# A change to a kernel

A Trainium2 kernel in Tile. Each change is traced through the code before it is run; then its result is given, and at the end why.

## The inputs

From the reference program:

~~~python
D_MODEL = 1024
BATCH = 1
SEQ = 1024
DEPTH = 2
CHUNK = 64
Q_BLOCK = 128
ROPE_THETA = 500000.0
NORM_EPS = 1e-6
N_MIXERS = 2
DA_HEADS = 8
DA_HEAD_DIM = D_MODEL // (2 * DA_HEADS)
DA_ROT = DA_HEAD_DIM // 4
MLA_HEADS = 16
MLA_Q_RANK = 384
MLA_KV_RANK = 256
MLA_NOPE = 64
MLA_ROPE = 32
MLA_V = 64
FFN_HIDDEN = 2816
CONV_WIDTH = 3
N_DA_LAYERS = (DEPTH + N_MIXERS - 1) // N_MIXERS
N_MLA_LAYERS = DEPTH // N_MIXERS
kernel_name = "hybrid_diffattn_mla_convffn"
_drawn_inputs = setup_inputs
def setup_inputs(seed: int = 0) -> dict:
    key = jax.random.key(seed)
    ks = jax.random.split(key, 24)
    f32 = jnp.float32
    def nrm(k, shape, scale):
        return jax.random.normal(k, shape, f32) * scale
    def gain(k, shape):
        return 1.0 + 0.01 * jax.random.normal(k, shape, f32)
    mla_in = MLA_Q_RANK + MLA_KV_RANK + MLA_ROPE
    return {
        "x": jax.random.normal(ks[0], (BATCH, SEQ, D_MODEL), f32),
        "attn_norm_g": gain(ks[1], (DEPTH, D_MODEL)),
        "ffn_norm_g": gain(ks[2], (DEPTH, D_MODEL)),
        "da_w_qkv": nrm(ks[3], (N_DA_LAYERS, D_MODEL, 3 * D_MODEL), D_MODEL ** -0.5),
        "da_lam_q1": nrm(ks[4], (N_DA_LAYERS, DA_HEAD_DIM), 0.1),
        "da_lam_k1": nrm(ks[5], (N_DA_LAYERS, DA_HEAD_DIM), 0.1),
        "da_lam_q2": nrm(ks[6], (N_DA_LAYERS, DA_HEAD_DIM), 0.1),
        "da_lam_k2": nrm(ks[7], (N_DA_LAYERS, DA_HEAD_DIM), 0.1),
        "da_subln_g": gain(ks[8], (N_DA_LAYERS, 2 * DA_HEAD_DIM)),
        "da_w_o": nrm(ks[9], (N_DA_LAYERS, D_MODEL, D_MODEL), D_MODEL ** -0.5),
        "mla_w_in": nrm(ks[10], (N_MLA_LAYERS, D_MODEL, mla_in), D_MODEL ** -0.5),
        "mla_q_norm_g": gain(ks[11], (N_MLA_LAYERS, MLA_Q_RANK)),
        "mla_kv_norm_g": gain(ks[12], (N_MLA_LAYERS, MLA_KV_RANK)),
        "mla_w_uq": nrm(ks[13], (N_MLA_LAYERS, MLA_Q_RANK, MLA_HEADS * (MLA_NOPE + MLA_ROPE)), MLA_Q_RANK ** -0.5),
        "mla_w_ukv": nrm(ks[14], (N_MLA_LAYERS, MLA_KV_RANK, MLA_HEADS * (MLA_NOPE + MLA_V)), MLA_KV_RANK ** -0.5),
        "mla_w_o": nrm(ks[15], (N_MLA_LAYERS, MLA_HEADS * MLA_V, D_MODEL), (MLA_HEADS * MLA_V) ** -0.5),
        "ffn_w_up": nrm(ks[16], (DEPTH, D_MODEL, 2 * FFN_HIDDEN), D_MODEL ** -0.5),
        "ffn_conv_w": nrm(ks[17], (DEPTH, CONV_WIDTH, 2 * FFN_HIDDEN), CONV_WIDTH ** -0.5),
        "ffn_conv_b": nrm(ks[18], (DEPTH, 2 * FFN_HIDDEN), 0.01),
        "ffn_w_down": nrm(ks[19], (DEPTH, FFN_HIDDEN, D_MODEL), FFN_HIDDEN ** -0.5),
        "final_norm_g": gain(ks[20], (D_MODEL,)),
    }
def setup_inputs(seed=0):
    import zlib
    import numpy as np
    out = dict(_drawn_inputs(seed))
    spreads = {}
    factors = {'attn_norm_g': 3.952,
     'ffn_norm_g': 6.366,
     'da_subln_g': 7.177,
     'mla_q_norm_g': 8.0,
     'mla_kv_norm_g': 21.677,
     'ffn_conv_b': 6.612,
     'final_norm_g': 34.883}
    for name, (base, spread) in spreads.items():
        noise = np.random.default_rng([zlib.crc32(name.encode()), seed]).standard_normal(out[name].shape)
        drawn = base * np.exp(spread * noise) if base else spread * noise
        out[name] = __import__('jax').numpy.asarray(drawn.astype(out[name].dtype))
    for name, factor in factors.items():
        out[name] = (out[name] * factor).astype(out[name].dtype)
    return out
~~~

## The kernel

This version passes the check below. Parts that the changes do not touch are left out, as marked.

~~~python
from contextlib import ExitStack
from types import SimpleNamespace
import numpy as np
import concourse.bass as bass
import concourse.tile as tile
from concourse import mybir
from concourse.masks import make_identity
F32 = mybir.dt.float32
F32R = mybir.dt.float32r
AF = mybir.ActivationFunctionType
ALU = mybir.AluOpType
AX = mybir.AxisListType
PSUM = bass.MemoryType.PSUM
DRAM = bass.MemoryType.DRAM
P = 128
S = 1024
D = 1024
NT = S // P
KD = D // P
EPS = 1e-6
NEG = -3.0e38
DA_HEADS = 8
DA_ROT = 16
LAMBDA_INIT = 0.8 - 0.6 * float(np.exp(-0.3 * 0))
MLA_HEADS = 16
# ... lines 26 to 31 left out
def blocks(n, step=512):
    return [(a, min(step, n - a)) for a in range(0, n, step)]
class Ring:
    def __init__(self, k, *places):
        self.k, self.places, self.n = k, places, 0
    def __call__(self, shape, dt=F32):
        place = self.places[self.n % len(self.places)]
        self.n += 1
        return self.k.at(place, shape, dt)
class Trunk:
# ... lines 42 to 47 left out
        self.ps = pool("ps", space=PSUM)
        self.dr = pool("dr", space=DRAM)
        self.n = 0
        for kind, count, size in (("s", 14, 2048), ("u", 16, 1024), ("h", 14, 512)):
# ... lines 52 to 56 left out
    def t(self, pool, tag, shape, bufs, dt=F32):
        return pool.tile(shape, dt, tag=tag, bufs=bufs, name=self.name(tag))
    def at(self, place, shape, dt=F32):
# ... lines 60 to 73 left out
    def stat(self, w=1):
        return self.t(self.sm, f"st{w}", [P, w], 16)
    def big(self):
        return self.t(self.ps, "S", [P, 1024], 2)
    def bank(self, tag="b"):
        return self.t(self.ps, tag, [P, 512], 1 if tag == "u" else 3)
    def mm3(self, out, lh, ll, rh, rl, first, last, onto=False):
        mm = self.nc.tensor.matmul
        mm(out, lh, rl, start=first, stop=False, skip_group_check=onto)
        mm(out, lh, rh, start=False, stop=False, skip_group_check=onto)
        mm(out, ll, rh, start=False, stop=last, skip_group_check=onto)
    def hi(self, out, src, eng=None):
        if eng is self.nc.vector:
            eng.tensor_copy(out, src)
        else:
            self.nc.scalar.copy(out, src)
    def lo(self, out, src, hi, eng=None):
        (eng or self.nc.vector).tensor_sub(out, src, hi.bitcast(F32))
    def fetch(self, src, w):
        raw = self.raw([P, w])
        self.nc.sync.dma_start(raw, src)
        return raw
    def split(self, place, raw, eng=None):
        w = self.at(place, [P, 2, raw.shape[-1]], F32R)
        self.hi(w[:, 0, :], raw)
        self.lo(w[:, 1, :], raw, w[:, 0, :], eng or self.nc.gpsimd)
        return w[:, 0, :], w[:, 1, :]
    def scale(self, x, s, eng):
        if eng == "A":
            self.nc.scalar.mul(x, x, s)
        else:
            self.nc.gpsimd.tensor_mul(x, x, s.to_broadcast(list(x.shape)))
# ... lines 106 to 109 left out
        self.nc.scalar.activation(junk, x, AF.Square, accum_out=s)
# ... lines 111 to 122 left out
        nc.scalar.activation(v, x, AF.Identity, bias=self.eps, scale=scale)
        nc.scalar.activation(t, v, AF.Ln)
        nc.scalar.activation(r, t, AF.Exp, scale=-0.5)
# ... lines 126 to 128 left out
    def turn_blocks(self, src, dst):
        n = src.shape[-1] // P
        ps = self.bank()
# ... lines 132 to 136 left out
    def spin(self, n):
        ps = self.bank("u")
# ... lines 139 to 147 left out
        self.ident = c("ident", [P, P])
        make_identity(nc, self.ident)
        self.row = self.at("u13", [8, P])
# ... lines 151 to 180 left out
    def rope(self, ring, acc, cos, sin, half_rot, rows=P):
# ... lines 182 to 184 left out
        nc.vector.stream_shuffle(sw[:rows], acc[:rows], swap)
        nc.vector.tensor_mul(r[:rows], acc[:rows], cos[:rows])
# ... lines 187 to 189 left out
    def turn(self, ring, p, probs):
        out = []
        for g in range(p + 1):
            ps = self.bank()
            which = [(0, 0), (0, 1), (1, 0), (1, 1)] if g < p else [(0, 0), (0, 1), (1, 1)]
            for j, (kb, t) in enumerate(which):
                k = (2 * g + kb) * P
                self.nc.tensor.transpose(ps[:, j * P : (j + 1) * P], probs[t][:, k : k + P], self.ident)
            m = len(which) * P
            x = ring([P, 2, 512], F32R)
            h, l = x[:, 0, :], x[:, 1, :]
            self.hi(h[:, :m], ps[:, :m])
            self.lo(l[:, :m], ps[:, :m], h[:, :m])
            out.append((h, l))
        return out
    @staticmethod
    def key_blocks(p, pt):
        for kb in range(2 * p + 2):
            last = kb == 2 * p + 1
            w = P if last else 2 * P
            yield kb, [x[:, (kb % 2) * 256 : (kb % 2) * 256 + w] for x in pt[kb // 2]], 2 * P - w
    @staticmethod
    def run(gen, n=None):
        while gen and (n is None or n > 0):
            try:
                next(gen[0])
            except StopIteration:
                gen.pop(0)
# ... lines 218 to 254 stand in the diff
        "S0 Vm' O'' Vs' M0a L0' U0 Vp' Wh M0b E0a E0b Va' A0' I0 U1 N2''' H1' L1' Vka' Wl N3''' Vkc' Us Um C0 S1 M1b M1a E1b A1' E1a Vkd' Up +U0 Vkb' Ua I1 Uqa Uqd C1 Uqf Uqe O' X0",
        "S0 U1 X1' Uqb' M0b T2' T0' Q2'' Q1'' M0a Uc T1' H0' H1' H2' L0' L2' Uqc' L1' Q3'' E0b +U0 A0' E0a I0 Ut S1 C0 X0 M1a +U1 +Wh M1b Uh A1' E1a F'' +Us Ul E1b I1 R1'' C1 +Um A2'",
    )
    DA_SECOND = "S0 I1' Vc' Ukd' H2'' M0 L2'' A1'' C0' X0' H3'' E0b L3'' U0 A2'' E0a Wh Vt' N3'''' A3'' O'' Wl' Q2'' C1' I0 X1' U1 C0 S1 X0 Us Vh' Q1'' T0' H0' Q3'' Up F'' Um M1 Ua Wl R1'' Vl' E1b V0 E1a L0' I1 A0' Uqa R2'' R3'' Uqd Uqe Uqb C1 X1 N1'' Uqc V1 T1 T0 Uqf H0"
    DA_END = (
        "O'' d0 Up X1' S1 S0 V0 R2''' Ua R3''' M1 d1 b0 b1 M0 c0 T0' V1 E1b N1''' T2' H0' L0' E1a c1 Uka +S1 d2 Vc E0a N2''' b2 Ukb E0b N3''' T1' +U0 T3' H2' H1' +M1 I1 +U1 I0 c2 +E1b +E1a L2' L1' d3 +Us A0' +Um C1 C0 H3'",
        "S0 M0 A1'' Up Ukc' b3 E0a L3'' Ua A2'' X0' A3'' Uqa Ukd' Uqc I1 O'' X1' Q1'' Q2'' Q3'' Uqb Uqd T0' H0' Uqf F'' E0b L0' Uqe g0 c3",
        "S0 h0 M0a I0' l0 C1' C0' R1''' E0a R2''' M0b g1 A0'' Y0 E0b X1' X0' S1 R3''' h1 g2 T0' N1''' O'' y0 M1b N2''' Vt'' H0' T1' E1b Z0 M1a Vh'' E1a L0' z0 H1' l1 Vl'' L1'",
        "S0 I1' A0'' h2 C1' I0' A1'' Y1 C0' O'' M0a X1' X0' y1 g3 T0' Q1'' M0b E0a T2' H0' N3'''' T1' H1' E0b L0' I0 l2 C0 Z1 Q2'' L1' z1 H2' h3",
        "S1' M1b' E1b' Y2 M1a' g4 Q3''' A0'' L2'' y2 E1a' A1'' F''' I1' Z2 C1' X0' R1''' R2''' l3 X1' R3''' T0' g5 z2 N1''' A2'' Y3 H0' O'' h4 L0' y3 T1' l4",
        "A0'' T2'' H2'' H1'' Z3 L1'' A1'' T3'' N2'''' L2'' H3'' Y4 A2'' h5 L3'' N3'''' g6 A3'' O'' Q1'' l5 z3 Q2'' Z4 g7 f h6 Q3'' Y5 z4 F'' R1'' R2'' l6 Z5",
        "b4 h7 Y6 R3''' b5 l7 z5 c5 b6 N1''' b7 Y7 c4 Z6 Z7 N2''' N3''' c6 z6 c7 z7",
    )
    def da_steps(self, attend, units, prepare, n, extra):
        E = mybir.EngineType
        steps, first = [], n - 4
        with self.tc.manual_schedule(engines={E.PE, E.DVE, E.Activation, E.Pool}):
            for t in range(-1, first + len(self.DA_END)):
                while len(steps) < min(n, t + 2):
                    x = len(steps)
                    steps.append(attend(x))
                    steps[x].parts.update(prepare(x))
                    for name, u in zip("UV", units(x)):
                        steps[x].parts.update({name + part: f for part, f in u.items()})
                row = self.DA_SECOND if t == 1 else self.DA_SCORE[t % 4] if t < first else self.DA_END[t - first]
                for name in row.split():
                    step = t - name.count("'") + name.count("+")
                    name = name.strip("+'")
                    if name in extra:
                        extra.pop(name)()
                    elif 0 <= step < n:
                        steps[step](name)
        assert not extra and not any(s.parts for s in steps)
    def diff_attention(self, o_d, project):
# ... lines 289 to 291 left out
        self.raw = self.ring(*self.cut("s13"))
        self.w = self.ring("s8", "s9", "s10", "s11")
        R = SimpleNamespace(
            k=self.ring("u0", "u1", "u2"), qh=self.ring("u3", "u4"), v=self.ring("u5", "u6", "u7"),
            P=self.ring("u8", "u9", "u10", "u11", "u12"), pT=self.ring("u13", "u14", "u15"),
            o=self.ring("h2", "h3"), fin=self.ring("h4", "h5", "h6", "h7"),
            rope=self.ring("h8", "h9", "h10", "h11"),
        )
        R.ql = [[self.at(place, [P, 512], F32R) for place in pair] for pair in (("h0", "h1"), ("h12", "h13"))]
# ... lines 301 to 303 left out
        heads = [dict(q=[None, None], k=[None, None], v=[None, None]) for _ in range(DA_HEADS)]
        raws = {}
        def fetch_w(h, which):
            if h < DA_HEADS:
                raws[h, which] = self.fetch(a["da_wqkv"][h, which], D)
        def split_w(h, which):
# ... lines 310 to 312 left out
            def high():
                st.raw = raws.pop((h, which))
                st.w = self.w([P, 2, D], F32R)
                heads[h]["w", which] = st.w[:, 0, :], st.w[:, 1, :]
                self.hi(st.w[:, 0, :], st.raw)
            def low():
                self.lo(st.w[:, 1, :], st.raw, st.w[:, 0, :], nc.gpsimd)
                fetch_w(*{1: (h, 2), 0: (h + 1, 1), 2: (h + 1, 0)}[which])
            return dict(Wh=high, Wl=low)
        def unit(h, which, half):
            hd = heads[h]
# ... lines 324 to 341 left out
        def turn(i, kg):
            ps = part_of[i, kg] = self.bank()
            for k in range(4):
                nc.tensor.transpose(ps[:, k * P : (k + 1) * P], x[i][:, (4 * kg + k) * P : (4 * kg + k + 1) * P], self.ident)
        def parts(i, kg):
            s = slice((i % 4) * P, (i % 4 + 1) * P)
            return part_of[i, kg].rearrange("p (k s) -> p k s", s=P), [H[part][i // 4][kg][:, :, s] for part in range(2)]
        def high(i):
            for kg in range(2):
                src, (hi, lo) = parts(i, kg)
                self.hi(hi, src)
        def low(i):
            for kg in range(2):
                src, (hi, lo) = parts(i, kg)
                self.lo(lo, src, hi)
# ... lines 357 to 359 left out
        def w_high(which):
            raw = raws[0, which]
# ... lines 362 to 368 left out
        def piece(which, part, ks=range(KD)):
# ... lines 370 to 372 left out
            for k in ks:
                wh, wl = (w[:, k * P : (k + 1) * P] for w in heads[0]["w", which])
# ... lines 375 to 387 left out
        raws[0, 2] = self.at("u14", [P, D])
# ... lines 389 to 484 left out
        def prepare(t):
            h, p = divmod(t, 4)
            parts = split_w(h + 1, (1, 0, 2)[p]) if p < 3 else {}
            if t == 0:
                fetch_w(1, 0)
            return parts
        def units(t):
            h, p = divmod(t, 4)
            todo = [[(h, 1, 1), (h, 2, 1)], [(h, 0, 1), (h + 1, 1, 0)], [(h + 1, 0, 0)], [(h + 1, 2, 0)]][p]
            return [unit(*u) for u in todo if u[0] < DA_HEADS]
# ... lines 495 to 497 left out
        acc = self.bank("u")
# ... lines 499 to 507 left out
        st = SimpleNamespace()
        lo, up = slice(0, 64), slice(64, 128)
        s = slice(half * 512, (half + 1) * 512)
        def products(ks):
            if ks[0] == 0:
                st.acc = self.bank("u")
            for k in ks:
                wh, wl = (w[:, k * P : (k + 1) * P] for w in W())
                rh, rl = (H[part][half][k // 4][:, k % 4, :] for part in range(2))
                self.mm3(st.acc, wh, wl, rh, rl, k == 0, k == KD - 1)
        def copy():
            st.v = R.rope([P, 512])
            nc.scalar.copy(st.v, st.acc)
        def turn():
            st.ps = self.bank()
            for k in range(4):
                nc.tensor.transpose(st.ps[:, k * P : (k + 1) * P], st.v[:, k * P : (k + 1) * P], self.ident)
        def turned(low):
            if low:
                self.lo(hd["v"][half][:, 1, :], st.ps, hd["v"][half][:, 0, :])
            else:
                hd["v"][half] = R.v([P, 2, 512], F32R)
                self.hi(hd["v"][half][:, 0, :], st.ps)
# ... lines 531 to 556 left out
        parts = {"0": lambda: products(range(0, 4)), "1": lambda: products(range(4, 8))}
# ... lines 558 to 579 left out
        lo, up = slice(0, 64), slice(64, 128)
# ... lines 581 to 609 left out
        nc, half = self.nc, KD // 2
        tiles = [i for pair in self.PAIRS for i in pair]
        raws, todo, halves = {}, {}, []
# ... lines 613 to 618 left out
        def high(i):
            w = self.at(places[i], [P, 2, D], F32R)
            W.append((w[:, 0, :], w[:, 1, :]))
            self.hi(W[i][0], raws[i])
        def low(i):
            self.lo(W[i][1], raws.pop(i), W[i][0], nc.vector if i % 2 or i >= half else nc.gpsimd)
# ... lines 625 to 629 left out
        def split(n):
            st = todo[n]
            if n < 2:
                halves.append(os[n]([P, 2, 512], F32R))
            st.oh, st.ol = (halves[n % 2][:, part].rearrange("p (k s) -> p k s", s=P) for part in range(2))
            self.hi(st.oh, st.o)
# ... lines 636 to 645 left out
        def add(n, b):
            x = X[tiles[n]]
            if n < 4:
                x = x[:, b : b + 512]
            nc.vector.tensor_add(x, x, todo[n].y)
# ... lines 651 to 671 left out
    def project_first(self, W, o_d, os, x_src, at, early, more):
        nc = self.nc
        X = [None] * NT
# ... lines 675 to 695 left out
        first, rest = slice(0, 512), slice(512, 1024)
        ks = range(4, 8)
        tiles = [i for pair in self.PAIRS for i in pair]
        T, raws, ys, banks, tmp, r, ends = {}, {}, {}, {}, {}, {}, {}
# ... lines 700 to 707 left out
        def turn(i, which=3):
            names = ("B11", "B21") if i < 4 else ("B12", "B22")
            for name, cols in list(zip(names, (first, rest)))[which == 2 : which]:
                ps = banks[name, i % 4] = self.bank("u" if name == "B22" else "b")
                x = normed(i, cols)
                for k in range(4):
                    nc.tensor.transpose(ps[:, k * P : (k + 1) * P], x[:, k * P : (k + 1) * P], self.ident)
# ... lines 715 to 720 left out
        def high(name, q):
            self.hi(dst(name, q, 0), source(name, q))
        def low(name, q, eng=dve):
            self.lo(dst(name, q, 1), source(name, q), dst(name, q, 0), eng)
        def copy(q):
            tmp["B12", q] = sums([P, 512])
            nc.scalar.copy(tmp["B12", q], banks["B12", q])
# ... lines 728 to 739 left out
        def add(i, y, cols=slice(0, D)):
            x, to = X[i]
            dve.tensor_add(to[:, cols], x[:, cols], y[:, cols])
# ... lines 743 to 807 left out
        last, st = ys[NT - 1], SimpleNamespace()
# ... lines 809 to 862 left out
    def up(self, layer, pl, g_d, follow):
        nc, a = self.nc, self.a
        add = nc.vector.tensor_add
        ring, sums, tmp, self.raw = self.ring(*pl.w), self.ring(*pl.sums), self.ring(*pl.tmp), self.ring(*pl.raw)
        order = lambda n: (self.ORDER if n >= 7 else self.ORDER0)[n % 7]
        first, rest = slice(0, 512), slice(512, 1024)
        W, raws, made, srcs = {}, {}, {}, {}
# ... lines 870 to 898 left out
        def low(upto, eng=None):
            while done.lo <= upto:
                n = done.lo
                done.lo += 1
                if n // 7 < NF:
                    self.lo(W[n][:, 1, :], srcs.pop(n), W[n][:, 0, :], eng)
        def prepare(upto):
            for n in range(done.hi, upto + 1):
                high(n)
                low(n, nc.gpsimd)
        fetch(0)
        def part(n, eng=None):
            high(n)
            low(n, eng or nc.gpsimd)
        T, tokens, region, inner = yield SimpleNamespace(part=part)
        def products(n, out, cols, onto=False):
            w, t = W[n], T[order(n)[1]]
            for k in range(4):
                wh, wl = (w[:, part, k * P : (k + 1) * P] for part in range(2))
                rh, rl = (t[part][:, k, cols] for part in range(2))
                self.mm3(out, wh, wl, rh, rl, k == 0 and not onto, k == 3, onto)
# ... lines 920 to 936 left out
        bank = dict(A11=one[:, rest], S1=one[:, first], S3=one[:, rest], A22=two[:, first], S4=two[:, rest], A12=two[:, first])
# ... lines 938 to 944 left out
        def product(j, cols):
            out = outs.get(j, bank.get(order(j)[0]))
            if out is None:
                out = outs[j] = self.bank("u")
            outs[j] = out
            products(j, out[:, cols], cols)
# ... lines 951 to 977 left out
        before = conv(0, u)
        before.base(1)
        closing = None
        for f in range(1, NF):
            X = Y = Z = V = None
            u = gate, val = [self.at(place, [P, S]) for place in (pl.u[2:] if f % 2 else pl.u[:2])]
            for j in range(7):
                n = 7 * f + j
                if j == 0:
                    X = self.bank()
                elif j == 1:
                    Y = self.bank()
                elif j == 2:
                    two = self.big()
                    Z, V = two[:, first], two[:, rest]
# ... lines 993 to 1051 left out
    def down(self, layer, pl, g_d, x_d, done, ahead):
        nc, a = self.nc, self.a
        ring, temps = self.ring(*pl.down), self.ring(*[f"h{i}" for i in (9, 8, 3, 0, 5, 6, 7, 4, 1, 2)])
        first, rest = slice(0, 512), slice(512, 1024)
        todo = [(n, (m, *self.DOWN[m]), j) for n, (group, order) in enumerate(self.GROUPS) for m in order for j in group]
        places, blocks, made, ops = {}, {}, {}, {}
# ... lines 1058 to 1084 left out
        def high(i):
            if i < len(todo):
                n, (m, *names), j = todo[i]
                w = ops[m, j] = ring([P, 4, 512], F32R)
                for part, name in zip((0, 2), names):
                    self.hi(w[:, part, :], value(j, name))
# ... lines 1091 to 1102 left out
        at = SimpleNamespace(low=0)
        def advance(to, most=2):
# ... lines 1105 to 1110 left out
        X, raws, plain = [], [], []
# ... lines 1112 to 1172 left out
        before, region = yield
# ... lines 1174 to 1211 left out
        for name, t, cols in (("C11", 0, first), ("C12", 0, rest), ("C21", 2, first), ("C22", 2, rest)):
            C[name] = [X[t + q // 2][:, q % 2, cols] for q in range(4)]
        steps = [done(i, X[i // 2][:, i % 2, :]) for i in range(NT)]
        banks = {}
        def products(y, n, m, j, q, group):
            w, tok = ops[m, j], slice(q * P, (q + 1) * P)
            onto = m in self.ONTO
            self.mm3(y, w[:, 0, tok], w[:, 1, tok], w[:, 2, :], w[:, 3, :], j == group[0] and not onto, j == group[-1], onto)
# ... lines 1220 to 1231 left out
        def step(name, *tiles):
            for i in tiles:
                getattr(steps[i], name)()
# ... lines 1235 to 1312 left out
    def mla_input(self, W, hts, turns, v_d, heads_of):
        nc, a = self.nc, self.a
        where = {}
        for (wh, wl), blocks_of in zip(W, self.PACKS):
            off = 0
# ... lines 1318 to 1331 left out
        cT = SimpleNamespace(q=lambda part, half, k: cq2[part][half] if k == 2 else cq[part][half][:, k, :],
                             kv=lambda part, half, k: ckv[part][half][:, k, :])
# ... lines 1334 to 1336 left out
        def latents(i):
            acc = self.big()
            for k in range(KD):
                for b, m, kind in ((0, 384, "q"), (512, 288, "kv")):
                    wh, wl = where[kind, k]
# ... lines 1342 to 1349 left out
        def turn(i, nat):
            half = i // 4
            s = slice((i % 4) * P, (i % 4 + 1) * P)
            ps = self.bank()
# ... lines 1354 to 1360 left out
            ps = self.bank()
# ... lines 1362 to 1368 left out
        def values(i):
# ... lines 1370 to 1392 left out
        for i in range(NT + 2):
# ... lines 1394 to 1400 left out
            if i < NT:
                nat[i] = latents(i)
                if turns:
                    turns.pop(0)()
            if i in (1, 5):
                latent_tiles(i // 4)
            if i == 1:
                late.wv = [self.split(f"s{4 + k}", self.fetch(a["mla_wuv"][k * P : (k + 1) * P, :], D)) for k in range(2)]
                heads = heads_of(cT)
            if i == 4:
                fetch_tab(0)
            if 0 <= i - 1 < NT:
                turn(i - 1, nat.pop(i - 1))
            if i >= 2:
                values(i - 2)
            if i == 5:
                rotary(0)
                fetch_tab(1)
            if i == NT:
                rotary(1)
                heads.share(1, 1)
            if i >= 8:
                heads.early()
        return heads
    def mla_heads(self, cT, v_d, o_d):
        nc, a = self.nc, self.a
        pairs = MLA_HEADS // 2
        heads = [dict() for _ in range(MLA_HEADS)]
        W, V, raws = {}, {}, {}
        w_places = [("u2", "u3"), ("u4", "u5")]
        v_ring, q_ring, t_ring = self.ring("s13", "s4"), self.ring("s1", "s11", "s5", "s9"), self.ring("h10", "h11", "h8")
        k_places, kT = ["s0", "s10", "s12", "s8"], []
        cs = self.at("u13", [P, S])
        nc.sync.dma_start(cs, a["rope_q"])
        R = SimpleNamespace(
            P=self.ring("u12", "u6", "u7", "u8", "u9"), pT=self.ring("u0", "u1", "u10", "u11"), o=self.ring("h4", "h5", "h6", "h7"),
# ... lines 1437 to 1481 stand in the diff
                lambda: q_unit(2 * p, 0), lambda: q_unit(2 * p, 1),
# ... lines 1483 to 1491 stand in the diff
            hi, lo = (V[0][:, i, :, part, :] for part in range(2))
            y = y.rearrange("p (h e) -> p h e", e=64)
            self.hi(hi, y)
            self.lo(lo, y, hi)
        def k_tiles(n):
            kT.extend(self.at(place, [P, 2, S], F32R) for place in k_places[len(kT) : n])
        def rotary(half, t):
            k_tiles(1)
            s = slice(half * 512, (half + 1) * 512)
            for x, r0 in enumerate((64, 96)):
                self.hi(kT[0][r0 : r0 + 32, :, s], t, nc.vector if x else None)
        def share(j, half):
            k_tiles(j + 1)
            s = slice(half * 512, (half + 1) * 512)
# ... lines 1506 to 1523 stand in the diff
                return [u() for u in pair_units(0)[1::2]]
            at = (2, 3, 4, 5, 6, 7) if p == 0 else (0, 1, 3, 4, 5, 7)
            return [pair_units(p + 1)[i]() for i in range(6) if at[i] == u and p + 1 < pairs]
        def attend(t):
# ... lines 1528 to 1534 stand in the diff
            prefetch.append(step)
            self.run(work)
        return SimpleNamespace(early=early, first=first, own=own, rotary=rotary, share=share, rest=rest)
class Step:
    def __init__(self, k, R, h, p, heads):
        self.k, self.R, self.h, self.p, self.hd, self.heads = k, R, h, p, heads[h], heads
        self.l, self.probs = [], []
    def turn(self):
        self.pt = self.k.turn(self.R.pT, self.p, self.probs)
class DaStep(Step):
    def __init__(self, k, R, h, p, heads, o_d):
        super().__init__(k, R, h, p, heads)
        self.dst = o_d[h, :, (p // 2) * 512 : (p // 2 + 1) * 512]
        self.sc, self.both, self.nm, self.l, self.e, self.ps, self.pt = {}, {}, {}, {}, {}, {}, {}
        self.one, self.o, self.tile = p < 2, None, {}
        add = lambda name, f, *args: self.parts.__setitem__(name, lambda: f(*args))
        self.parts = {}
        for j in range(2):
            add(f"S{j}", self.scores, j)
            if self.one:
                add(f"M{j}", self.peak, j, 0)
            for c in range(2):
                if not self.one:
                    add(f"M{j}{'ab'[c]}", self.peak, j, c)
                add(f"E{j}{'ab'[c]}", self.exp, j, c)
            add(f"I{j}", self.invert, j)
            add(f"C{j}", self.scale, j)
            add(f"X{j}", self.mix, j)
        for g in range(p + 1):
            add(f"T{g}", self.turn, g)
            add(f"H{g}", self.high, g)
            add(f"L{g}", self.low, g)
            add(f"A{g}", self.product, g)
        add("O", self.copy)
# ... lines 1569 to 1574 left out
    def __call__(self, *names):
        for name in names:
            if name in self.parts:
                self.parts.pop(name)()
    def scores(self, j):
        k, nc, hd = self.k, self.k.nc, self.hd
# ... lines 1581 to 1583 left out
        qs = slice((i % 4) * P, (i % 4 + 1) * P)
        sc = self.sc[j] = []
        for c in range(2):
            if c == 0 or not self.one:
                ps = k.big()
            sc.append(ps[:, c * 512 : c * 512 + n] if self.one else ps[:, :n])
        self.both[j] = ps.rearrange("p (c n) -> p c n", c=2)
        for b, m in blocks(n):
            kt = hd["k"][b // 512]
# ... lines 1593 to 1595 left out
    def peak(self, j, c):
# ... lines 1597 to 1600 left out
        nm = self.nm[j]
# ... lines 1602 to 1604 left out
        else:
            sc = self.sc[j][c]
            nc.vector.memset(sc[0:64, n - 64 : n], NEG)
            nc.vector.tensor_reduce(nm[:, c : c + 1], sc, axis=AX.X, op=ALU.max, negate=True)
    def exp(self, j, c):
# ... lines 1610 to 1617 left out
        k.nc.scalar.activation(e, self.sc[j][c], AF.Exp, bias=self.nm[j][:, c : c + 1], accum_out=self.l[j][:, c : c + 1])
    def invert(self, j):
        k = self.k
        l = self.l[j]
        k.nc.vector.reciprocal(l, l)
        k.nc.vector.tensor_scalar_mul(l[:, 1:2], l[:, 1:2], k.neglam)
    def scale(self, j):
        self.k.scale(self.e[j][0], self.l[j][:, 0:1], "P" if self.one else "A")
# ... lines 1626 to 1628 left out
    def turn(self, g):
        k = self.k
        ps = k.bank()
        which = [(0, 0), (0, 1), (1, 0), (1, 1)] if g < self.p else [(0, 0), (0, 1), (1, 1)]
        for j, (kb, t) in enumerate(which):
            c = (2 * g + kb) * P
            k.nc.tensor.transpose(ps[:, j * P : (j + 1) * P], self.e[t][0][:, c : c + P], k.ident)
        self.ps[g] = ps[:, : len(which) * P]
    def high(self, g):
        x = self.R.pT([P, 2, 512], F32R)
        m = self.ps[g].shape[-1]
        self.pt[g] = x[:, 0, :], x[:, 1, :]
        self.k.hi(x[:, 0, :m], self.ps[g])
    def low(self, g):
        m = self.ps[g].shape[-1]
        h, l = self.pt[g]
        self.k.lo(l[:, :m], self.ps[g], h[:, :m])
    def product(self, g):
# ... lines 1647 to 1649 left out
        for kb, (ah, al), c0 in k.key_blocks(p, {x: self.pt.get(x, self.pt[g]) for x in range(p + 1)}):
# ... lines 1651 to 1653 left out
    def copy(self):
        p = self.p
        if p % 2 == 0:
            self.hd["o", p // 2] = self.R.o([P, 512])
        self.out = self.hd["o", p // 2]
        self.k.nc.scalar.copy(self.out[:, (p % 2) * 256 : (p % 2 + 1) * 256], self.o)
# ... lines 1660 to 1670 left out
    def total(self):
        k = self.k
        self.ss = k.bank()
        k.nc.tensor.matmul(self.ss, k.ones, self.sl, start=True, stop=False)
        k.nc.tensor.matmul(self.ss, k.ones, self.sh, start=False, stop=True)
    def root(self, x):
        k, act = self.k, self.k.nc.scalar.activation
        if x == 0:
            self.r, self.tmp = self.R.fin([P, 512]), self.R.fin([P, 512])
            act(self.tmp, self.ss, AF.Ln, bias=k.eps, scale=1.0 / P)
        elif x == 1:
            act(self.r, self.tmp, AF.Exp, scale=-0.5)
        else:
            act(self.tmp, self.r, AF.Square, scale=(0.5 / P) ** 0.5)
    def newton(self, x):
        k, stt = self.k, self.k.nc.vector.scalar_tensor_tensor
        if x == 0:
            stt(self.tmp, self.ss, EPS * P, self.tmp, ALU.add, ALU.mult)
        elif x == 1:
            stt(self.r, self.tmp, 1.5, self.r, ALU.subtract, ALU.mult)
        else:
            stt(self.r, self.out, k.g_sub, self.r, ALU.mult, ALU.mult)
            k.nc.sync.dma_start(self.dst, self.r)
class MlaStep(Step):
    def __init__(self, k, R, h, p, heads, V, o_d):
# ... lines 1696 to 1741 stand in the diff
        nc = tc.nc
        k.constants()
        dram = lambda name, shape: k.dr.tile(shape, F32, name=name)
        o_d = [dram(f"o_d{l}", [KD, P, S]) for l in range(2)]
        v_d = dram("v_d", [KD, P, NT, P])
        x_d = [dram(f"x_d{l}", [S, D]) for l in range(3)]
        g_d = [dram(f"g_d{l}", [NF, P, S]) for l in range(2)]
        units = lambda *ids: [f"u{i}" for i in ids]
        slots = lambda *ids: [f"s{i}" for i in ids]
        halves = lambda *ids: [f"h{i}" for i in ids]
        def pieces(slot):
            cut = []
            def piece(i):
                if not cut:
                    cut.extend(k.cut(slot))
                return cut[i]
            return [lambda: piece(0), lambda: piece(1)]
        def prefetcher(w_o, W, places, later):
            raws = []
            half = KD // 2
            def step():
                while raws:
                    W.append(k.split(places[len(W)], raws.pop(0), nc.vector if len(W) % 2 else None))
                while len(W) + len(raws) < half and len(raws) < 2:
                    i = len(W) + len(raws)
                    raws.append(k.fetch(w_o[i * P : (i + 1) * P, :], D))
            def finish():
                while raws or len(W) < half:
                    step()
                for i, place in zip(range(half, KD), later):
                    raws.append(k.at(place, [P, D]))
                    nc.sync.dma_start(raws[-1], w_o[i * P : (i + 1) * P, :])
            def rest():
                if raws:
                    W.append(k.split(places[len(W)], raws.pop(0), nc.vector))
            return step, finish, rest
        W = []
        first = {}
# ... lines 1780 to 1783 left out
        X = [None] * NT
        project = lambda *os: k.project_tokens(a["da_w_o"], W, slots(*range(8)), units(10, 11, 12, 13), o_d[0], a["x"], X, at, os)
        k.diff_attention(o_d[0], project)
        k.raw = k.ring("u14", "u15")
        pl = SimpleNamespace(
            T=dict(B11=slots(0, 1), B21=slots(2, 3), B22=slots(8, 9), T1=slots(12, 13), T2=slots(10, 11), T3=slots(4, 5), T4=slots(6, 7)),
            w=units(12, 13, 11, 10, 0, 1), sums=halves(9, 10, 11, 3, 8, 0), tmp=halves(1, 2, 4, 5, 6, 7), u=units(8, 9, 2, 3), t=units(6, 7),
            raw=units(14, 15, 4, 5),
# ... lines 1792 to 1794 left out
        pl.units = [["u12", s8[1], s9[1], "u6", "u7"], units(4, 9, 0, 5, 8), ["u1", "u14", "u11", s8[0], "u2"], ["u13", "u15", "u10", s9[0], "u3"]]
# ... lines 1796 to 1802 left out
        def part_in(hi, lo, j):
            raw = in_raws[j]
# ... lines 1805 to 1807 left out
        def ahead(m, pl):
# ... lines 1809 to 1825 left out
        def done(i, x):
# ... lines 1827 to 1838 left out
            def turn():
                ht = ht_ring([P, 2, KD, P], F32R)
                hts.append(ht)
                for k0 in (0, 4):
                    k.turn_blocks(x[:, k0 * P : (k0 + 4) * P], lambda part: ht[:, part, k0 : k0 + 4, :])
# ... lines 1844 to 1850 left out
        k.raw = k.ring("u14", "u15")
        heads = k.mla_input(W_in, hts, turns, v_d, lambda cT: k.mla_heads(cT, v_d, o_d[1]))
        W = []
        step, finish, rest = prefetcher(a["mla_w_o"], W, slots(2, 3, 6, 7, 1, 10, 0, 11), units(6, 7, 8, 9))
# ... lines 1855 to 1857 left out
        X = k.project_first(W, o_d[1], k.ring(*halves(0, 1, 2, 3)), x_d[1], lambda q, i: k.at(next(places), [P, D]), 0, rest)
        pl = SimpleNamespace(
            T=dict(B11=slots(4, 9), B21=slots(12, 8), B22=slots(5, 13), T1=slots(6, 7), T2=slots(2, 3), T3=slots(10, 11), T4=slots(0, 1)),
            w=units(6, 7, 9, 8, 2, 3), sums=halves(9, 10, 11, 3, 8, 0), tmp=halves(1, 2, 4, 5, 6, 7), u=units(0, 1, 12, 13), t=units(10, 11),
            raw=units(14, 15, 4, 5),
# ... lines 1863 to 1865 left out
        pl.units = [["u6", s5[1], s13[1], "u10", "u11"], units(4, 1, 2, 5, 0), ["u3", "u14", "u9", s5[0], "u12"], ["u7", "u15", "u8", s13[0], "u13"]]
# ... lines 1867 to 1893 left out
        def ahead(m, pl):
# ... lines 1895 to 1907 left out
def layouts(x, attn_norm_g, ffn_norm_g, da_w_qkv, da_lam_q1, da_lam_k1, da_lam_q2, da_lam_k2,
# ... lines 1909 to 1927 left out
    kv = mla_w_ukv[0].reshape(2, P, KD, 2, 128)
# ... lines 1929 to 1931 left out
    ], axis=-1))
# ... lines 1933 to 1963 left out
~~~

## The check

Each version is built for the chip and then run in the instruction-level simulator with its race detector on. The run must end, and the outputs must be finite and agree with the reference within bounds. A version can fail by a data race, a semaphore race, a deadlock, NaN or inf, wrong values, a read of memory that it has not written, or a refusal by the build. The simulator fills memory that was never written with NaN and refuses most reads of bytes that still belong to an earlier tile. Tile gives a tile its slot at its first write; tiles of one tag take their slots in the order in which the code first writes them, while other ready work may be reordered; a deadlock over slots is found when the kernel is built.

## Change 1, to the kernel above

~~~diff
--- before.py
+++ after.py
@@ -218,37 +218,30 @@
                 continue
             if n is not None:
                 n -= 1
-    def steps(self, attend, units, prepare, n, apart=False):
-        steps = []
-        for t in range(n + 2):
-            now = before = None
-            u = []
-            if t < n:
-                now = attend(t)
-                steps.append(now)
-                prepare(t)
-                u = units(t)
-                now.scores(0)
-            if 0 < t <= n:
-                before = steps[t - 1]
-            alone = u[:-1] if apart else []
-            if alone:
-                u = u[-1:]
-            self.run(alone or u, 2 if alone else 1)
-            if before:
-                before.turn()
-            self.run(alone)
-            if now:
-                now.weigh(0)
-                now.scores(1)
-            self.run(u)
-            if before:
-                before.product()
-            if now:
-                now.weigh(1)
-            if t >= 2:
-                steps[t - 2].finish()
-            yield
+    MLA_PLAIN = "f w x g y z k s r p S0 N0 E0 U0 V0 T0' H0' L0' T1' H1' L1' T2' H2' L2' T3' H3' L3' R0 P0 S1 N1 E1 Uh0 Um Uh Ul Ul0 Uh1 Ul1 Vh0 Vm Vh Vl Vl0 Vh1 Vl1 A0' A1' A2' A3' c' d' R1 P1"
+    def mla_steps(self, attend, units, prepare, n):
+        E = mybir.EngineType
+        steps = {}
+        def step(x):
+            if x not in steps and 0 <= x < n:
+                steps[x] = attend(x)
+                steps[x].parts.update(prepare(x))
+                for name, parts in zip("UV", units(x)):
+                    steps[x].parts.update({name + part: f for part, f in parts.items()})
+        def row(t, names):
+            for name in names.split():
+                x = t - name.count("'") + name.count("+")
+                step(x)
+                if 0 <= x < n:
+                    steps[x](name.strip("+'"))
+        for t in range(n + 1):
+            step(t)
+            row(t, self.MLA_PLAIN)
+            if t != n:
+                yield
+        assert not any(s.parts for s in steps.values())
+        yield
+        yield
     DA_SCORE = (
         "S0 S1 M0 Up O'' R2''' V0 X1' R3''' N1''' M1 T1' Ua E0a H1' L1' Uka E1a T0' H0' T2' Ukb Ukc V1 E0b L0' I0 E1b A0' N2''' T3'",
         "S0 I1' Vc' Ukd' H2'' M0 L2'' A1'' C0' X0' H3'' E0b L3'' U0 A2'' E0a Wh Vt' N3'''' A3'' O'' Wl' Q2'' C1' I0 X1' U1 C0 S1 X0 Us Vh' Wl Q1'' T0' H0' Q3'' Up F'' Um M1 Ua R1'' Vl' E1b V0 E1a L0' I1 A0' Uqa R2'' R3'' Uqd Uqe Uqb C1 X1 N1'' Uqc V1 T1 T0 Uqf H0",
@@ -1437,45 +1430,54 @@
         )
         def fetch_w(p):
             raws["w"] = self.fetch(a["mla_w"][p], D)
-        def split_w(p):
-            raw = raws["w"]
+        def high_w(p):
             W[p] = [self.at(x, [P, D], F32R) for x in (w_places[p % 2] if p else self.cut("s9"))]
-            self.hi(W[p][0], raw)
-            self.lo(W[p][1], raw, W[p][0], nc.gpsimd)
+            self.hi(W[p][0], raws["w"])
+        def low_w(p):
+            self.lo(W[p][1], raws["w"], W[p][0], nc.gpsimd)
         def fetch_v(p):
             raws["v"] = self.fetch(v_d[p].rearrange("p k e -> p (k e)"), D)
-        def split_v(p):
+        def high_v(p):
             rv = raws["v"].rearrange("p (k h e) -> p k h e", h=2, e=64)
-            V[p] = v = v_ring([P, NT, 2, 2, 64], F32R)
-            self.hi(v[:, :, :, 0, :], rv)
-            self.lo(v[:, :, :, 1, :], rv, v[:, :, :, 0, :], nc.gpsimd)
+            V[p] = v_ring([P, NT, 2, 2, 64], F32R)
+            self.hi(V[p][:, :, :, 0, :], rv)
+        def low_v(p):
+            rv = raws["v"].rearrange("p (k h e) -> p k h e", h=2, e=64)
+            self.lo(V[p][:, :, :, 1, :], rv, V[p][:, :, :, 0, :], nc.gpsimd)
         def q_unit(h, half):
-            if half == 0:
-                heads[h]["q"] = q_ring([P, 2, S], F32R)
-            q = heads[h]["q"]
-            acc = self.bank()
-            off = (h % 2) * 384
-            for k in range(3):
-                wh, wl = (w[:, off + k * P : off + (k + 1) * P] for w in W[h // 2])
-                self.mm3(acc, wh, wl, cT.q(0, half, k), cT.q(1, half, k), k == 0, k == 2)
-            yield
+            st = SimpleNamespace()
             s = slice(half * 512, (half + 1) * 512)
-            t = t_ring([P, 512])
-            nc.vector.tensor_mul(t, acc, cs[:, s])
-            self.hi(q[:, 0, s], t)
-            self.lo(q[:, 1, s], t, q[:, 0, s], nc.gpsimd if h > 1 else None)
+            def products():
+                if half == 0:
+                    heads[h]["q"] = q_ring([P, 2, S], F32R)
+                st.q = heads[h]["q"]
+                st.acc = self.bank()
+                off = (h % 2) * 384
+                for k in range(3):
+                    wh, wl = (w[:, off + k * P : off + (k + 1) * P] for w in W[h // 2])
+                    self.mm3(st.acc, wh, wl, cT.q(0, half, k), cT.q(1, half, k), k == 0, k == 2)
+            def turned():
+                st.t = t_ring([P, 512])
+                nc.vector.tensor_mul(st.t, st.acc, cs[:, s])
+            return {
+                "0": products, "m": turned, "h": lambda: self.hi(st.q[:, 0, s], st.t),
+                "l": lambda: self.lo(st.q[:, 1, s], st.t, st.q[:, 0, s], nc.gpsimd if h > 1 else None),
+            }
         def k_unit(p, half):
-            acc = self.bank()
-            for k in range(2):
-                wh, wl = (w[:, 768 + k * P : 768 + (k + 1) * P] for w in W[p])
-                self.mm3(acc, wh, wl, cT.kv(0, half, k), cT.kv(1, half, k), k == 0, k == 1)
-            yield
+            st = SimpleNamespace()
             s = slice(half * 512, (half + 1) * 512)
-            for j in range(2):
-                k = heads[2 * p + j]["k"] = kT[(2 * p + j) % 4]
-                src = acc[j * 64 : j * 64 + 64]
-                self.hi(k[0:64, 0, s], src)
-                self.lo(k[0:64, 1, s], src, k[0:64, 0, s])
+            def products():
+                st.acc = self.bank()
+                for k in range(2):
+                    wh, wl = (w[:, 768 + k * P : 768 + (k + 1) * P] for w in W[p])
+                    self.mm3(st.acc, wh, wl, cT.kv(0, half, k), cT.kv(1, half, k), k == 0, k == 1)
+            def high(j):
+                heads[2 * p + j]["k"] = kT[(2 * p + j) % 4]
+                self.hi(heads[2 * p + j]["k"][0:64, 0, s], st.acc[j * 64 : j * 64 + 64])
+            def low(j):
+                k = heads[2 * p + j]["k"]
+                self.lo(k[0:64, 1, s], st.acc[j * 64 : j * 64 + 64], k[0:64, 0, s])
+            return {"0": products, "h0": lambda: high(0), "l0": lambda: low(0), "h1": lambda: high(1), "l1": lambda: low(1)}
         def pair_units(p):
             return [
                 lambda: k_unit(p, 0), lambda: k_unit(p, 1),
@@ -1483,9 +1485,12 @@
                 lambda: q_unit(2 * p + 1, 0), lambda: q_unit(2 * p + 1, 1),
             ]
         fetch_w(0)
-        split_w(0)
+        high_w(0)
+        low_w(0)
         def first(*which):
-            self.run([pair_units(0)[x]() for x in which])
+            for x in which:
+                for part in pair_units(0)[x]().values():
+                    part()
         def own(i, y):
             if i == 0:
                 V[0] = v_ring([P, NT, 2, 2, 64], F32R)
@@ -1506,18 +1511,24 @@
             self.hi(kT[j][64:128, :, s], kT[0][64:128, :, s])
         def prepare(t):
             p, u = divmod(t, 8)
+            parts = {}
             if t == 0:
-                fetch_w(1)
+                parts["f"] = lambda: fetch_w(1)
             if t == 1:
-                split_w(1)
-                k_tiles(4)
+                parts.update(w=lambda: high_w(1), x=lambda: low_w(1), k=lambda: k_tiles(4))
             if 3 <= t < 7:
-                share(2 + (t - 3) // 2, (t - 3) % 2)
-            for at, ahead, f in ((2, 1, fetch_v), (4, 1, split_v), (5, 2, fetch_w), (7, 2, split_w)):
-                if u == at and p + ahead < pairs:
-                    f(p + ahead)
+                parts["s"] = lambda: share(2 + (t - 3) // 2, (t - 3) % 2)
+            if u == 2 and p + 1 < pairs:
+                parts["g"] = lambda: fetch_v(p + 1)
+            if u == 4 and p + 1 < pairs:
+                parts.update(y=lambda: high_v(p + 1), z=lambda: low_v(p + 1))
+            if u == 5 and p + 2 < pairs:
+                parts["f"] = lambda: fetch_w(p + 2)
+            if u == 7 and p + 2 < pairs:
+                parts.update(w=lambda: high_w(p + 2), x=lambda: low_w(p + 2))
             if t >= 4 * MLA_HEADS - 10:
-                prefetch[0]()
+                parts["r"] = lambda: prefetch[0]()
+            return parts
         def units(t):
             p, u = divmod(t, 8)
             if t == 0:
@@ -1528,7 +1539,7 @@
             h, u = divmod(t, 4)
             return MlaStep(self, R, h, ((3, 2, 1, 0) if h + 1 == MLA_HEADS else (1, 0, 3, 2))[u], heads, V, o_d)
         prefetch = []
-        work = [self.steps(attend, units, prepare, 4 * MLA_HEADS)]
+        work = [self.mla_steps(attend, units, prepare, 4 * MLA_HEADS)]
         def early():
             self.run(work, 1)
         def rest(step):
@@ -1696,46 +1707,86 @@
         super().__init__(k, R, h, p, heads)
         self.V = V
         self.dst = o_d[h // 2, (h % 2) * 64 : (h % 2) * 64 + 64, (p // 2) * 512 : (p // 2 + 1) * 512]
+        self.sc, self.nm, self.pt, self.ps, self.o = {}, {}, {}, {}, None
+        self.parts = {}
+        add = lambda name, f, *args: self.parts.__setitem__(name, lambda: f(*args))
+        for j in range(2):
+            for name, f in zip("SNERP", (self.scores, self.peak, self.exp, self.invert, self.weigh)):
+                add(f"{name}{j}", f, j)
+        for g in range(p + 1):
+            for name, f in zip("THLA", (self.turn, self.high, self.low, self.product)):
+                add(f"{name}{g}", f, g)
+        add("c", self.copy)
+        add("d", self.total)
+    def __call__(self, name):
+        if name in self.parts:
+            self.parts.pop(name)()
     def scores(self, j):
-        k, nc = self.k, self.k.nc
+        k = self.k
         i = 2 * self.p + j
         n = (i + 1) * P
         q, kt = self.hd["q"], self.hd["k"]
         qs = slice(i * P, (i + 1) * P)
-        nm, l = k.stat(), k.stat()
+        self.sc[j] = sc = k.big()[:, :n]
+        for b, m in blocks(n):
+            k.mm3(sc[:, b : b + m], q[:, 0, qs], q[:, 1, qs], kt[:, 0, b : b + m], kt[:, 1, b : b + m], True, True)
+    def peak(self, j):
+        nc, sc = self.k.nc, self.sc[j]
+        n = sc.shape[-1]
+        self.nm[j] = self.k.stat()
+        nc.vector.memset(sc[0:64, n - 64 : n], NEG)
+        nc.vector.tensor_reduce(self.nm[j], sc, axis=AX.X, op=ALU.max, negate=True)
+    def exp(self, j):
+        sc, l = self.sc[j], self.k.stat()
+        n = sc.shape[-1]
         if j == 0 or n > 512:
             self.e = self.R.P([P, S])
-        sc, e = k.big()[:, :n], self.e[:, :n] if n > 512 else self.e[:, j * 512 : j * 512 + n]
-        for b, m in blocks(n):
-            k.mm3(sc[:, b : b + m], q[:, 0, qs], q[:, 1, qs], kt[:, 0, b : b + m], kt[:, 1, b : b + m], True, True)
-        nc.vector.memset(sc[0:64, n - 64 : n], NEG)
-        nc.vector.tensor_reduce(nm, sc, axis=AX.X, op=ALU.max, negate=True)
-        nc.scalar.activation(e, sc, AF.Exp, bias=nm, accum_out=l)
+        e = self.e[:, :n] if n > 512 else self.e[:, j * 512 : j * 512 + n]
+        self.k.nc.scalar.activation(e, sc, AF.Exp, bias=self.nm[j], accum_out=l)
         self.l.append(l)
         self.probs.append(e)
+    def invert(self, j):
+        self.k.nc.vector.reciprocal(self.l[j], self.l[j])
     def weigh(self, j):
-        nc, l, e = self.k.nc, self.l[j], self.probs[j]
-        nc.vector.reciprocal(l, l)
-        self.k.scale(e, l[:, 0:1], "P")
-    def product(self):
+        self.k.scale(self.probs[j], self.l[j][:, 0:1], "P")
+    def turn(self, g):
+        self.ps[g] = self.k.bank()
+        for j, (kb, t) in enumerate(self.blocks(g)):
+            b = (2 * g + kb) * P
+            self.k.nc.tensor.transpose(self.ps[g][:, j * P : (j + 1) * P], self.probs[t][:, b : b + P], self.k.ident)
+    def blocks(self, g):
+        return [(0, 0), (0, 1), (1, 0), (1, 1)] if g < self.p else [(0, 0), (0, 1), (1, 1)]
+    def high(self, g):
+        x = self.R.pT([P, 2, 512], F32R)
+        m = len(self.blocks(g)) * P
+        self.pt[g] = x[:, 0, :], x[:, 1, :]
+        self.k.hi(x[:, 0, :m], self.ps[g][:, :m])
+    def low(self, g):
+        m = len(self.blocks(g)) * P
+        h, l = self.pt[g]
+        self.k.lo(l[:, :m], self.ps[g][:, :m], h[:, :m])
+    def product(self, g):
         k, nc, h, p = self.k, self.k.nc, self.h, self.p
-        cols = slice((p % 2) * 256, (p % 2 + 1) * 256)
-        half = p // 2
-        first = ("o", half) not in self.hd
-        if first:
-            self.hd["o", half] = self.R.o([64, 512])
-        t = self.hd["o", half]
-        o = k.bank("u")[:, :256]
+        if g == 0:
+            if ("o", p // 2) not in self.hd:
+                self.hd["o", p // 2] = self.R.o([64, 512])
+                self.first = True
+            else:
+                self.first = False
+            self.o = k.bank("u")[:, :256]
         for kb, (ah, al), c0 in k.key_blocks(p, self.pt):
-            v = self.V[h // 2][:, kb, h % 2].rearrange("p a e -> p (a e)")
-            nc.tensor.matmul(o[:, c0:], v, al, start=kb == 0, stop=False)
-            nc.tensor.matmul(o[:, c0:], v, ah, start=False, stop=kb == 2 * p + 1)
-        nc.scalar.copy(t[:, cols], o[64:128])
-        nc.vector.tensor_add(t[:, cols], t[:, cols], o[0:64])
-        if not first:
-            nc.scalar.dma_start(self.dst, t)
-    def finish(self):
-        pass
+            if kb // 2 == g:
+                v = self.V[h // 2][:, kb, h % 2].rearrange("p a e -> p (a e)")
+                nc.tensor.matmul(self.o[:, c0:], v, al, start=kb == 0, stop=False)
+                nc.tensor.matmul(self.o[:, c0:], v, ah, start=False, stop=kb == 2 * p + 1)
+    def copy(self):
+        self.t = self.hd["o", self.p // 2][:, (self.p % 2) * 256 : (self.p % 2 + 1) * 256]
+        self.k.nc.scalar.copy(self.t, self.o[64:128])
+    def total(self):
+        nc = self.k.nc
+        nc.vector.tensor_add(self.t, self.t, self.o[0:64])
+        if not self.first:
+            nc.scalar.dma_start(self.dst, self.hd["o", self.p // 2])
 def kernel_body(tc, a, out):
     with ExitStack() as ctx:
         k = Trunk(tc, ctx, a)
~~~

### Trace

1. The hunks, in order.
   - Hunk 1: the generator `steps` becomes the row string `MLA_PLAIN` and `mla_steps`. It fixes the trace order of scores, units, transposes and products.
   - Hunk 2: `split_w`/`split_v` split into `high_*`/`low_*`. `q_unit` and `k_unit` become dicts of closures over PSUM tag "b" banks, the `q_ring` tiles, `t_ring` and `kT`.
   - Hunk 3: `first` runs every part of its units.
   - Hunk 4: `prepare` returns parts `f w x k s g y z r`.
   - Hunk 5: `work` calls `mla_steps`.
   - Hunk 6: `MlaStep` is cut into S N E R P, T H L A, c, d. It touches PSUM tags "S" (2), "b" (3) and "u" (1), rings `R.P` and `R.pT`, and `R.o`.

2. Does the generator still yield often enough for `early` and `rest`? The loop covers t = 0..64 and yields for t = 0..63. Two more yields follow, so the count is 66, equal to the old `range(n + 2)`. `early` runs twice (i = 8 and 9), giving rows 0 and 1. Row 64 holds only primed names of step 63. The count holds.

3. Does every step part have a name in the row? S0 N0 E0 R0 P0, S1 N1 E1 R1 P1, T/H/L/A 0 to 3, c and d are all present. The prepare keys f w x g y z k s r are present too. "p" names nothing, and `__call__` ignores a missing part. `q_unit` keys 0 m h l give U0 Um Uh Ul. `k_unit` keys 0 h0 l0 h1 l1 give U0 Uh0 Ul0 Uh1 Ul1. For V the same set is there: V0 Vh0 Vm Vh Vl Vl0 Vh1 Vl1. The assertion on leftover parts therefore passes for anything placed in `parts`.

4. How many units can a step bring? For t > 0, `at = (2, 3, 4, 5, 6, 7)` or `(0, 1, 3, 4, 5, 7)` has distinct entries, so there is at most one, named U. For t = 0 the hunk's last context line `if t == 0:` is followed by `return [u() for u in pair_units(0)[1::2]]`. `pair_units(0)` has six entries: k(0,0), k(0,1), q(0,0), q(0,1), q(1,0), q(1,1). The slice [1::2] takes k(0,1), q(0,1), q(1,1), which is three.

5. What does the new code do with three? `for name, parts in zip("UV", units(x))` stops at two letters. U is k(0,1) and V is q(0,1). The dict of `q_unit(1, 1)` is built and thrown away, its parts never enter `steps[0].parts`, and so the assertion cannot notice. The removed code ran the whole list: `self.run(u)` emptied it.

6. Could `q_unit(1, 1)` run elsewhere? `first(*which)` may be called from lines left out in `mla_input`. Half 1 reads `cT.q(0, 1, k)`, which needs latents of tiles 4 to 7. Tile 7 is turned by `turn(i - 1, ...)` at i = 8, and `heads.early()` follows in that same iteration, running row 0. The omitted lines 1394 to 1400 stand before that turn. The [0::2] units are the half-0 ones that `first` can supply early. The passing code made the half-1 units in row 0, and a second call from a hidden line would have been duplicate work. Units for t = 1..7 come from `pair_units(p + 1)`, so they concern heads 2 and 3. No printed line writes head 1's half 1.

7. Who reads those bytes? Head 1 has steps t = 4..7 with p = 1, 0, 3, 2. Step 6 has p = 3, so `scores(0)` takes i = 6 and `qs = slice(768, 896)`. Step 7 has p = 2 with i = 4 and 5, columns 512 to 767. Both lie in columns 512 to 1023 of `heads[1]["q"]`, a `[P, 2, S]` tile from `q_ring`. Its half 0 alone was written, by `q_unit(1, 0)`. The tile has its slot by that first write, but columns 512 to 1023 of both parts hold either nothing or what an earlier tile of that SBUF slot left. The matmul in row 6 reads them as the stationary operand. The simulator refuses such bytes if they belong to an earlier tile; if they were never written, they hold its NaN fill. Some such read is certain on every schedule.

8. Would a slot deadlock stop the build earlier? Tag "b": row 0 opens U0 and V0 together and has no T', so two of three banks are used. In later rows U0 holds one while each Tg', Hg', Lg' opens and releases one, so the fit is good. Tag "S": S0 is read by N0 and E0 before S1 is traced, with two buffers. Tag "u": each step's o is opened at A0' and released by c' and d' in the same row.

9. Rings. `R.pT` has four places, and a p = 3 step fills four by H0'..H3' before A0'..A3' read them. The next row's H0' comes after those products, so no waiting cycle arises. `R.P` has five places with at most two taken per step. Row t+1 takes one or two in E0 before T' frees row t's, for four at most. E1 comes after the transposes.

10. W and V places. `high_w(p + 2)` at u = 7 reuses the place of `W[p]`, whose last readers are pair p units, traced during pair p-1. `high_v(1)` at t = 4 takes the second `v_ring` place. `q_ring` reaches "s9" with head 3 at t = 6, after `W[0]`, cut from s9, was last read in row 0.

11. Are the product accumulation groups intact? With `if kb // 2 == g`, kb runs 0, 1, then 2, 3, so `start` is set only at kb = 0 and `stop` at kb = 2p+1. No other "u" bank writer comes between. The Trainium skill states that a flagged first matmul clears bits over its bank and quadrants and later ones accumulate. That chain is unchanged.

12. Weighing: the rings, banks and flags close. The dropped third unit of step 0 does not, and it is met in row 6 whatever the schedule. The forecast is a refused read of unwritten or stale bytes in head 1's q tile, ahead of any value comparison. NaN or wrong values would only be its later consequence.

Verdict before the run: it reads memory that it has not written, or goes out of bounds (chance of passing: 4 in 100).

### Result

The version read memory that it had not written, or went out of bounds.

~~~text
RuntimeError: Attempt to read data for sbuf tensor s11_1931_11670 (id: 1402) accessed memory that's potentially conflicting with
  - s11_1881_11357 (line 58, 
~~~

## Trying a fix

Step 5 found it: `zip("UV", units(x))` drops `q_unit(1, 1)`. In the cut message, `s11` is the second `q_ring` place, head 1's q; `s11_1931_11670` is likely that tile, and `s11_1881_11357` the earlier holder. A third letter, traced in row 0, restores the missing writes.

~~~diff
--- before.py
+++ after.py
@@ -219,5 +219,5 @@
             if n is not None:
                 n -= 1
-    MLA_PLAIN = "f w x g y z k s r p S0 N0 E0 U0 V0 T0' H0' L0' T1' H1' L1' T2' H2' L2' T3' H3' L3' R0 P0 S1 N1 E1 Uh0 Um Uh Ul Ul0 Uh1 Ul1 Vh0 Vm Vh Vl Vl0 Vh1 Vl1 A0' A1' A2' A3' c' d' R1 P1"
+    MLA_PLAIN = "f w x g y z k s r p S0 N0 E0 U0 V0 T0' H0' L0' T1' H1' L1' T2' H2' L2' T3' H3' L3' R0 P0 S1 N1 E1 Uh0 Um Uh Ul Ul0 Uh1 Ul1 Vh0 Vm Vh Vl Vl0 Vh1 Vl1 W0 Wm Wh Wl A0' A1' A2' A3' c' d' R1 P1"
     def mla_steps(self, attend, units, prepare, n):
         E = mybir.EngineType
@@ -227,5 +227,5 @@
                 steps[x] = attend(x)
                 steps[x].parts.update(prepare(x))
-                for name, parts in zip("UV", units(x)):
+                for name, parts in zip("UVW", units(x)):
                     steps[x].parts.update({name + part: f for part, f in parts.items()})
         def row(t, names):
~~~

Row 0 now writes columns 512 to 1023 of both parts of head 1's q, ahead of steps 6 and 7. The third bank opens after the U and V banks have had their last reads traced, so three "b" banks suffice. `t_ring` gives its three places in turn, and `W[0]` is last read in row 0, before head 3 takes "s9". Only step 0 has a W unit. The remaining risk is a second fault hidden behind the refused read, or a clash in left-out lines. Chance of passing: 88 in 100.

The patched version passed the check.

The run confirms that tracing `q_unit(1, 1)` in row 0 closes the refused read, and that no second fault stood behind it; the patched version was not run on a chip. The patch cures the fault and gives up no part of the change. `zip("UVW", units(x))` would still drop a fourth unit without a word. The run tests both edits together, so neither is proven alone.

## Why change 1 failed

The rule that an earlier tile's bytes may not be read comes from the checker's stated behaviour. That every listed unit must run comes from the code: before the change `self.run(u)` emptied the whole list, whatever its length. By the code a chip would be harmed too: head 1's scores for queries 512 to 1023 would use leftover bytes (not run).

The trace in hindsight. The forecast was right. Steps 4 and 5 decided it, and steps 6 and 7 carried it to row 6.

Step 9 is false in "takes one or two in E0 before T' frees row t's, for four at most". Part `E0` calls `exp(0)`, which takes exactly one `R.P` tile, so at most three are live before the transposes.

Step 10 is false for p = 0 in "reuses the place of `W[p]`". `high_w(2)` takes `w_places[0]`, while `W[0]` came from `self.cut("s9")`.

Step 6 partly rested on left-out lines, for what `first` supplies. The fix's reading of `s11` as head 1's q rests on them too, for the order in which the units of half 0 take their `q_ring` places. Step 7 left "nothing" or an earlier tile's bytes open, and the message settles it as an earlier tile's. The patched version leaves the rings and flags of steps 8 to 11 as they were, except that row 0 now takes a third "b" bank, after the last traced reads of the first two.

To carry over. When a list of work that was run whole becomes named parts through `zip` with fixed letters, count the longest list it can return, the first trip's included. A leftover-parts assertion cannot see what `zip` dropped.
